# A change to a kernel

A Trainium2 kernel in raw Bass. Each change is traced through the code before it is run; then its result is given, and at the end why.

## The inputs

From the reference program:

~~~python
D_MODEL = 1024
BATCH = 1
SEQ = 256
DEPTH = 1
HEAD_DIM = 64
N_Q_HEADS = 8
N_KV_HEADS = 2
Q_PER_KV = N_Q_HEADS // N_KV_HEADS
ATTN_WIDTH = N_Q_HEADS * HEAD_DIM
KV_WIDTH = N_KV_HEADS * HEAD_DIM
WINDOW = 128
ATTN_BLOCK = WINDOW
ROPE_THETA = 10000.0
CONV_WIDTH = D_MODEL - ATTN_WIDTH
CONV_K = 3
IN_PROJ_WIDTH = ATTN_WIDTH + 2 * KV_WIDTH + 3 * CONV_WIDTH
SPLITS = (ATTN_WIDTH, ATTN_WIDTH + KV_WIDTH, ATTN_WIDTH + 2 * KV_WIDTH,
          ATTN_WIDTH + 2 * KV_WIDTH + CONV_WIDTH, ATTN_WIDTH + 2 * KV_WIDTH + 2 * CONV_WIDTH)
PEER_HEADS = 8
PEER_KEYS = 128
PEER_EXPERTS = PEER_KEYS * PEER_KEYS
PEER_TOPK = 16
PEER_QDIM = 256
PEER_HALF = PEER_QDIM // 2
PEER_CHUNK = 128
N_MOD = 6
EPS = 1e-6
NEG = -1e30
N_META = 16
S5_WIDTH = D_MODEL // 2
S5_GROUP = 16
S5_GROUPS = S5_WIDTH // S5_GROUP
S5_STATE = 64
DT_MIN = 1e-3
DT_MAX = 1e-1
M_HEADS = 4
M_DK = D_MODEL // 8
M_DV = D_MODEL // 4
M_QK_WIDTH = M_HEADS * M_DK
M_V_WIDTH = M_HEADS * M_DV
M_CHUNK = 64
def setup_inputs(seed=0):
    out = dict(first_inputs(seed))
    for name, value in second_inputs(seed + 1).items():
        if name != "x":
            out[name + "_2"] = value
    return out
def setup_inputs(seed=0):
    import zlib
    import numpy as np
    out = dict(_drawn_inputs(seed))
    spreads = {}
    factors = {'norm1_g': 6.857,
     'q_norm_g': 8.0,
     'k_norm_g': 8.0,
     'sinks': 64.0,
     'attn_out_g': 8.0,
     'conv_out_g': 8.0,
     'norm2_g': 8.0,
     'peer_wq': 3.906,
     'peer_subkeys': 3.933,
     'peer_u': 4.337,
     'peer_v': 3.873,
     'qk_conv_b_2': 8.0,
     's5_lambda_re_2': 64.0,
     's5_lambda_im_2': 58.248,
     's5_log_dt_2': 60.952,
     's5_b_re_2': 64.0,
     's5_b_im_2': 64.0,
     's5_c_re_2': 64.0,
     's5_c_im_2': 64.0,
     'm_norm_g_2': 7.803,
     'ln1_b_2': 2.681,
     'b_up_2': 4.607,
     'ln2_b_2': 2.759}
    for name, (base, spread) in spreads.items():
        noise = np.random.default_rng([zlib.crc32(name.encode()), seed]).standard_normal(out[name].shape)
        drawn = base * np.exp(spread * noise) if base else spread * noise
        out[name] = __import__('jax').numpy.asarray(drawn.astype(out[name].dtype))
    for name, factor in factors.items():
        out[name] = (out[name] * factor).astype(out[name].dtype)
    return out
~~~

## The kernel

This version passes the check below. Parts that the changes do not touch are left out, as marked.

~~~python
from contextlib import ExitStack
import math
import numpy as np
import concourse.bass as bass
from concourse import mybir
ALU = mybir.AluOpType
ACT = mybir.ActivationFunctionType
F32 = mybir.dt.float32
U32 = mybir.dt.uint32
I32 = mybir.dt.int32
X = mybir.AxisListType.X
P = 128
D = 1024
# ... lines 14 to 18 left out
HD = 64
NQ, NKV = 8, 2
QPK = NQ // NKV
AW = NQ * HD
QKW = (NQ + NKV) * HD
# ... lines 24 to 44 left out
GW = 12
# ... lines 46 to 95 left out
    def add(name, w, c, n, k0=0, kt=KD, gs=(), last=None):
# ... lines 97 to 99 left out
    def ada(lo, hi, summed=True):
# ... lines 101 to 112 left out
    ada(5, 6, summed=False)
    conv(2, "cu")
    groups[-1] += [("ada", 5)]
    ada(8, 9, summed=False)
# ... lines 117 to 125 left out
    ada(11, 12, summed=False)
# ... lines 127 to 207 left out
def build(nc, T, out):
    with ExitStack() as ctx:
# ... lines 210 to 213 left out
        def over(ap, axis, n):
            ap = ap.unsqueeze(axis)
            shape = list(ap.shape)
            shape[axis] = n
            return ap.broadcast_to(shape)
# ... lines 219 to 224 left out
        G = sb("gathered", [P, GW * D])
        vec = sb("vectors", [P, 4 * D])
        pack = sb("pack", [P, PACK_W])
        ident = sb("ident", [P, P])
        ones = sb("ones", [P, P])
        mask = sb("mask", [P, 2, P])
# ... lines 231 to 236 left out
        rope_t = sb("rope_t", [P, 4, TT, HD // 2])
        inv_freq = sb("inv_freq", [P, HD // 2])
# ... lines 239 to 246 left out
        st = sb("stats", [P, 96])
        pos_i = sb("pos_i", [P, TT], I32)
        w_gates = sb("w_gates", [P, 2 * MH * KD + 32 + MH])
        gate_rows = w_gates[:, 2 * MH * KD:]
        b_if = sb("b_if", [MH, 2])
        s5_dt = sb("s5_log_dt", [P, SI])
        s5_mag = sb("s5_mag", [P, SI])
        s5_th = sb("s5_theta", [P, SI])
        col2 = sb("mlstm_cols", [P, 52])
        psum = ctx.enter_context(nc.psum_tensor("psum", [P, 8, 512], F32))
        def pk(name):
            a, b = PACK_AT[name]
            return pack[:, a:b]
        hp = G[:, 0:1032].rearrange("p (m n) -> p m n", m=CT)
# ... lines 261 to 266 stand in the diff
        slots = {_s: ring[:, _s, :] for _s in range(RING)}
        slots.update({RING: G[:, 8192:12288], SCRATCH: wk[:, 4096:8192]})
        out_parts = [modr[:, 512 * _k:512 * (_k + 1)] for _k in range(4)]
        out_parts += [hbuf[:, 1, 512 * _k:512 * (_k + 1)] for _k in range(2)]
        out_parts += [vec[:, 512 * _k:512 * (_k + 1)] for _k in range(2)]
        spare_u = uT[:, :, :].rearrange("p m n -> p (m n)")
        def query_part(k, lo, hi):
            if k < 2:
                return spare_u[:, 512 * k + lo:512 * k + hi]
            if k < 4:
                return hbuf[:, 0, 512 * (k - 2) + lo:512 * (k - 2) + hi]
            if k < 6:
                return vec[:, 2816 + 512 * (k - 4) + lo:2816 + 512 * (k - 4) + hi]
            if k < 7:
# ... lines 281 to 283 left out
            return mask[:, :, :].rearrange("p b n -> p (b n)")[:, lo - 256:hi - 256]
        cy = uT[:, :, 0:SEQ]
        kT = wk[:, 3840:4096]
# ... lines 287 to 291 left out
        rp = wk[:, 2304:3584].rearrange("p (n a b) -> p n a b", n=2, b=HD // 2)
        A1, A2, attn_g = vec[:, 0:D], vec[:, D:2 * D], vec[:, 2 * D:2 * D + AW]
        qg, kg = vec[:, 2560:2624], vec[:, 2624:2688]
        sinks = vec[:, 2688:2696]
# ... lines 296 to 312 left out
        rows = G[:, :].rearrange("p (s n) -> p s n", s=NU + NV)
# ... lines 314 to 325 left out
        turn_b = [mask[:, :, :].rearrange("p b (i n) -> p (b i) n", n=16),
# ... lines 327 to 339 left out
        vtok = G[:, 0:3 * MH * (DV + 1)].rearrange("p (t h n) -> p t h n", t=3, h=MH)
# ... lines 341 to 343 left out
        otok = G[:, 3084:5132].rearrange("p (t n) -> p t n", t=TT)
        gs = G[:, 5132:7180].rearrange("p (t n) -> p t n", t=TT)
        gm = G[:, GM_END - 2048:GM_END].rearrange("p (t n) -> p t n", t=TT)
        qkT = G[:, GM_END:GM_END + 8 * LEN].rearrange("p (m n) -> p m n", m=8)
        row_b = G[0:MH, 11404:12220].rearrange("p (s n) -> p s n", s=3)
# ... lines 349 to 353 left out
        for _lo in (GM_END - 2 * QW, GM_END):
            s5_tables.append(tuple(G[:, _lo + QW * i:_lo + QW * (i + 1)].rearrange("p (i n) -> p i n", i=4)
# ... lines 356 to 364 left out
        fin = G[:, 0:2048].rearrange("p (t n) -> p t n", t=TT)
        ff_sum = G[:, 2048:10240].rearrange("p (c s g n) -> p c s g n", c=8, s=4, g=2)
        first_kept, common = G[:, 10240:10752], G[:, 10752:11264]
        x_sum = G[:, 0:2048].rearrange("p (s g n) -> p s g n", s=4, g=4)
        up_first, up_common = (G[:, 11264 + 256 * _i:11520 + 256 * _i].rearrange("p (m n) -> p m n", m=2)
# ... lines 370 to 378 left out
        turned = sem("turned")
# ... lines 380 to 383 left out
        def flag(name):
            if name not in S_:
                S_[name] = sem(name)
            return S_[name]
        def group_wait(eng, name, i):
            g = (name, i)
            eng.wait_ge(bank_full[GROUP_BANK[g]], GROUP_USE[g] + 1)
        def bank_of(name, i):
            return psum[:, GROUP_BANK[(name, i)], :]
        def read_out(ins, name, i):
            ins.then_inc(bank_free[GROUP_BANK[(name, i)]], 1)
        block = ctx.enter_context(nc.Block())
        ss, sd, rs = (st[:, 2 * i:2 * i + 2] for i in range(3))
# ... lines 397 to 402 stand in the diff
        hrs = col2[:, 44:52]
        hbn = wk[:, 7168:7216].rearrange("p (a s) -> p a s", s=6)
        hmv = wk[:, 7216:7232].rearrange("p (a s) -> p a s", s=2)
        css = wk[:, 3584:3840]
        lr, th, thk, thc, mag, cosv, sinv, lbr, lbi, fr, fi, n2, ta, tb, ts_ = (
            s5c[:, i, :] for i in range(15))
# ... lines 409 to 416 stand in the diff
        for e in sorted(SCORE_AT):
            if min(x for x in SCORE_AT if x > TURN_H2) == e:
                turns += [("h2", 1, q) for q in range(2)]
            turns += [("sc", t, b) for b, t in SCORE_AT[e]]
        turns += [("ln0", i, 0) for i in range(4)]
        turns += [("meta", 0, q) for q in range(2)]
        turns += [("h0", 0, q) for q in range(2)] + [("bd", c, 0) for c in range(2)] + [("vm", 0, 0)]
        turns += [("h0", 1, q) for q in range(2)] + [("if", 0, 0), ("if", 1, 0)]
        turns += [("vm", 1, 0)]
        turns += [("ga", 0, 0)]
        for nm in ("hm", "mix", "hb"):
            turns += [(nm, t, q) for t in range(TT) for q in range(2)]
        turn_no = {u: n for n, u in enumerate(turns)}
        def turn_bank(*u):
            return psum[:, 4 + turn_no[u] % 2, :]
        def turn_wait(eng, *u):
            eng.wait_ge(turned, turn_no[u] + 1)
        def turn_read_wait(eng, *u):
            eng.wait_ge(turn_read, turn_no[u] + 1)
# ... lines 436 to 447 left out
        def _(sp):
            for c, (_, w, k0, kt, col, n) in enumerate(CHUNKS):
# ... lines 450 to 457 left out
                if c == LATE_QUERY:
                    sp.wait_ge(flag("conv_merged"), 2)
                    sp.wait_ge(flag("S_shifted"), 4)
# ... lines 461 to 478 left out
                if c == GATE_FILL:
                    turn_read_wait(sp, "sc", TT - 1, 3)
# ... lines 481 to 520 left out
        def _(pool):
            pool.memset(ident[:, :], 0.0)
            pool.memset(ones[:, :], 1.0)
            pool.memset(mask[:, :, :], 0.0)
# ... lines 525 to 530 left out
            for j in range(HD // 2):
                pool.memset(inv_freq[:, j:j + 1], float(np.float32(THETA) ** np.float32(-2.0 * j / HD)))
            pool.drain()
            pool.affine_select(out=ident[:, :], in_=ident[:, :], compare_op=ALU.not_equal, fill=1.0,
                               base=0, pattern=[[-1, P]], channel_multiplier=1)
            pool.affine_select(out=mask[:, 0, :], in_=mask[:, 0, :], compare_op=ALU.is_gt, fill=NEG,
                               base=0, pattern=[[1, P]], channel_multiplier=-1)
            pool.affine_select(out=mask[:, 1, :], in_=mask[:, 1, :], compare_op=ALU.is_ge, fill=NEG,
# ... lines 539 to 546 left out
            pool.tensor_tensor(meta_rows[:, :], ident[:, 0:32], ident[:, 32:64], ALU.add)
            for j in (2, 3):
                pool.drain()
                pool.tensor_tensor(meta_rows[:, :], meta_rows[:, :], ident[:, 32 * j:32 * j + 32],
# ... lines 551 to 606 left out
        def _(pe):
            used = [0]
            w_out = [None, None]
            def begin_turn(*u):
                if turn_no[u] >= 2:
                    pe.wait_ge(turn_read, turn_no[u] - 1)
                return turn_bank(*u)
            def transpose_tile(name, t, src, rows_=P, ready=None, parts=(0, 1)):
                for q in parts:
                    bank = begin_turn(name, t, q)
                    if ready and q == parts[0]:
                        pe.wait_ge(*ready)
                    for j in range(4):
                        k = 4 * q + j
                        last = pe.transpose(bank[:, j * rows_:(j + 1) * rows_],
                                            src[:, k * P:(k + 1) * P], ident[0:rows_, 0:rows_])
                    last.then_inc(turned, 1)
# ... lines 624 to 656 left out
            def ada(i, w=None):
                bank = begin_turn("ada", i, 0)
# ... lines 659 to 665 left out
                last.then_inc(turned, 1)
            def ada_sum(i):
                turn_read_wait(pe, "ada", i, 0)
# ... lines 669 to 683 left out
            def tile_by_tile(name, src, ready, products, turn=None, before=None):
# ... lines 685 to 691 left out
                for t in range(TT):
# ... lines 693 to 696 left out
                    turn_read_wait(pe, name, t, units - 1 if t else 0)
                    for j, (nm, index, n) in enumerate(products):
                        if t == 0:
                            w[j] = next_chunk()
                        second = (lambda: turn_read_wait(pe, name, 0, units - 1)) if t == 0 and j == 0 else None
# ... lines 702 to 706 left out
            def first_chunk(name, ready, nm):
                w = next_chunk()
                transpose_tile(name, 0, hbuf[:, 0, :], ready=(flag(ready), 1))
                turn_read_wait(pe, name, 0, 0)
                for t in range(TT):
                    lo, hi = t * P, (t + 1) * P
                    for m in range(4):
# ... lines 714 to 716 left out
                        for k in range(KD):
                            if t == 0 and m == 0 and k == KD // 2:
                                turn_read_wait(pe, name, 0, 1)
# ... lines 720 to 725 left out
                    if t == 0:
                        turn_read_wait(pe, name, 1, 1)
            def turn_h1(t, q):
                bank = begin_turn("h1", t, q)
                pe.wait_ge(flag("h1_ready"), TT * q + t + 1)
                for j in range(4):
                    k = 4 * q + j
                    last = pe.transpose(bank[:, j * P:(j + 1) * P], hbuf[:, t, k * P:(k + 1) * P],
                                        ident[:, :])
                last.then_inc(turned, 1)
            def half_product(name, t, w, q, n):
# ... lines 737 to 739 left out
                turn_read_wait(pe, "h1", t, q)
# ... lines 741 to 745 left out
            def keep_warm(n):
                for _ in range(n):
                    pe.matmul(psum[:, 7, 0:P], ident[:, :], ident[:, :], start=True, stop=True)
# ... lines 749 to 779 left out
            def turn_rotated(t):
                pe.wait_ge(flag("rope_done"), t + 1)
                bank = begin_turn("qT", t, 0)
                for j in range(QPK):
                    last = pe.transpose(bank[:, j * P:(j + 1) * P],
                                        qkr[:, t, j * P:(j + 1) * P], ident[:, :])
                last.then_inc(turned, 1)
                bank = begin_turn("kT", t, 0)
                pe.transpose(bank[:, 0:P], qkr[:, t, AW:QKW], ident[:, :]).then_inc(turned, 1)
            def unit_scores(unit):
                t, s = unit // NKV, unit % NKV
                nk = P * (t + 1)
                if unit:
                    pe.wait_ge(flag("O_read"), unit)
                turn_read_wait(pe, "kT", t, 0)
                for j in range(QPK):
                    last = pe.matmul(psum[:, 6 + j // 2, (j % 2) * 256:(j % 2) * 256 + nk],
# ... lines 797 to 802 stand in the diff
                for b in range(t + 1):
                    bank = begin_turn("P", t, 2 * s + b)
                    for j in range(QPK):
                        last = pe.transpose(bank[:, j * P:(j + 1) * P],
                                            S[:, j, b * P:(b + 1) * P], ident[:, :])
                    last.then_inc(turned, 1)
            def unit_values(unit):
                t, s = unit // NKV, unit % NKV
                turn_read_wait(pe, "P", t, 2 * s + t)
                for j in range(QPK):
                    for b in range(t + 1):
                        last = pe.matmul(psum[:, 6, j * HD:(j + 1) * HD], pT[:, b, j, :],
                                         qkv[:, b, QKW + s * HD:QKW + (s + 1) * HD],
                                         start=(b == 0), stop=(b == t))
                last.then_inc(flag("O_full"), 1)
            def conv_in(nm, m, w):
                by_feature(nm, m, w, m, 0, SEQ)
            w = next_chunk(ADA_CHUNK[4] + 1)
            conv_in("cc", 0, w)
            conv_in("cc", 1, w)
# ... lines 823 to 841 stand in the diff
            row_total(5)
            unit_scores(2)
            conv_in("cb", 1, w)
            ada(9, next_chunk(ADA_CHUNK[9]))
            conv_in("cb", 2, w)
            unit_turn(2)
            conv_in("cb", 3, w)
            ada_sum(8)
            unit_values(2)
            bank = begin_turn("css", 0, 0)
            pe.wait_ge(flag("conv_sq"), 1)
            for m in range(CT):
                last = pe.matmul(bank[:, 0:SEQ], ones[:, :], hp[:, m, 0:SEQ],
                                 start=(m == 0), stop=(m == CT - 1))
            last.then_inc(turned, 1)
            unit_scores(3)
# ... lines 858 to 860 left out
            def turn_attention(t):
                bank = begin_turn("m", t, 0)
                pe.wait_ge(flag("attn_normed"), t + 1)
                for j in range(4):
                    last = pe.transpose(bank[:, j * P:(j + 1) * P], attn[:, t, j * P:(j + 1) * P],
                                        ident[:, :])
                last.then_inc(turned, 1)
            def score_step(b, t, name="sc", js=range(4)):
                bank = begin_turn(name, t, b)
# ... lines 870 to 873 left out
                last.then_inc(turned, 1)
# ... lines 875 to 888 left out
            turn_read_wait(pe, "m", 0, 0)
# ... lines 890 to 893 left out
            unit_turn(3)
            unit_values(3)
# ... lines 896 to 909 left out
            turn_read_wait(pe, "h2", 0, 0)
            wq_w = {0: next_chunk(QUERY[0])}
            group("wqa", 0, lambda k: wq_w[0](k, 0, P), lambda k: featT[:, k, 0:P], KD, P, P,
                  mid=lambda: turn_read_wait(pe, "h2", 0, 1))
# ... lines 914 to 921 left out
            turn_read_wait(pe, "m", 1, 0)
# ... lines 923 to 951 left out
            for e in range(EXPERTS):
# ... lines 953 to 964 left out
                if e == min(WQB_AT):
                    turn_read_wait(pe, "h2", 1, 1)
# ... lines 967 to 979 left out
                if e in GATE_SUM_AT:
# ... lines 981 to 983 left out
                    else:
                        turn_read_wait(pe, "ada", i, 0)
                    group("ada", i, lambda k: (ones if i in ROWS else quarter_rows)[:, :],
                          lambda k: gate_parts[i], 1, P, 512)
                if e in LN0_AT:
                    i = LN0_AT[e]
                    bank = begin_turn("ln0", i, 0)
                    if i == 0:
                        pe.wait_ge(flag("in_ln0"), 48)
                    pe.matmul(bank, ones[0:1, :], vec[0:1, 512 * i:512 * (i + 1)],
                              start=True, stop=True).then_inc(turned, 1)
            pe.wait_ge(flag("sum_read"), 1)
            for e in range(EXPERTS):
# ... lines 997 to 1002 left out
                if e == min(U0_AT):
                    turn_read_wait(pe, "h0", 0, 1)
# ... lines 1005 to 1021 left out
            for c in range(2):
                bank = begin_turn("bd", c, 0)
                for q in range(4):
                    last = pe.transpose(bank[:, q * P:(q + 1) * P], bd[:, c, q * P:(q + 1) * P],
                                        ident[:, :])
                last.then_inc(turned, 1)
            def meta_parts(n, w):
                bank = begin_turn("vm", n, 0)
# ... lines 1030 to 1033 left out
                last.then_inc(turned, 1)
            def meta_sum(n):
                turn_read_wait(pe, "vm", n, 0)
# ... lines 1037 to 1048 left out
            turn_read_wait(pe, "h0", 1, 0)
            def s5_in(q, c):
                if c == 0:
                    read_wait(pe, "u1", q)
                    if q == 0:
                        turn_read_wait(pe, "bd", 1, 0)
# ... lines 1055 to 1072 left out
            for m in range(4):
                by_feature("u1", m, in2_chunks["u"], m, lo1, hi1,
                           mid=(lambda: turn_read_wait(pe, "h0", 1, 1)) if m == 0 else None)
# ... lines 1076 to 1088 left out
            bank = begin_turn("if", 0, 0)
# ... lines 1090 to 1095 left out
            last.then_inc(turned, 1)
            meta_sum(0)
            s5_out(0)
            turn_read_wait(pe, "if", 0, 0)
            bank = begin_turn("if", 1, 0)
            pe.matmul(bank[0:32 + MH, 0:LEN], gate_rows, if_part, start=True,
                      stop=True).then_inc(turned, 1)
# ... lines 1103 to 1121 left out
            bank = begin_turn("ga", 0, 0)
            for h in range(MH):
                pe.matmul(bank[32 * h:32 * h + 32, MH - 1:MH], row_b[:, 0, 0:32], ident[0:MH, h:h + 1],
                          start=True, stop=True)
            for t in range(TT):
                lo = META + t * P
                pe.transpose(bank[:, MH * (1 + t):MH * (2 + t)], row_b[:, 0, lo:lo + P],
                             ident[0:MH, 0:MH])
                last = pe.transpose(bank[:, MH * (3 + t):MH * (4 + t)], row_b[:, 2, lo:lo + P],
                                    ident[0:MH, 0:MH])
            last.then_inc(turned, 1)
# ... lines 1133 to 1136 left out
            for h in range(MH):
                last = pe.matmul(psum[:, 6 + h // 2, (h % 2) * SEQ:(h % 2 + 1) * SEQ],
                                 ident[0:MH, h:h + 1].broadcast_to([MH, P]), row_b[:, 1, META:LEN],
# ... lines 1140 to 1172 left out
            def heads_pair(n):
# ... lines 1174 to 1176 left out
                elif n == 1:
                    turn_read_wait(pe, "ga", 0, 0)
# ... lines 1179 to 1283 left out
        def _(act):
# ... lines 1285 to 1291 left out
            load(qg, rowvec("q_norm_g", 0, HD), "in_vec")
            load(kg, rowvec("k_norm_g", 0, HD), "in_vec")
            load(sinks, rowvec("sinks", 0, NQ), "in_vec")
# ... lines 1295 to 1303 left out
            def read_turn(dst, src, *u, func=None, **kw):
                turn_wait(act, *u)
                ins = act.activation(dst, src, func, **kw) if func else act.copy(dst, src)
                ins.then_inc(turn_read, 1)
            def read_ada(i):
# ... lines 1309 to 1311 left out
                read_turn(ada_part[:, ADA_ORDER.index(i) % 2, :], turn_bank("ada", i, 0), "ada", i, 0)
# ... lines 1313 to 1319 left out
            def to_features(name, t, lo, width=P, parts=(0, 1)):
                for q in parts:
                    src = turn_bank(name, t, q)[:, 0:4 * width].rearrange("p (j n) -> p j n", j=4)
                    read_turn(featT[:, 4 * q:4 * q + 4, lo:lo + width], src, name, t, q)
# ... lines 1324 to 1328 left out
            for q in range(2):
                read_ada(2 + q)
                read_ada(q)
                for t in range(TT):
                    src = turn_bank("h1", t, q).rearrange("p (j n) -> p j n", j=4)
                    read_turn(featT[:, 4 * q:4 * q + 4, t * P:(t + 1) * P], src, "h1", t, q)
            def read_heads(t):
                read_group(qkv[:, t, 0:AW], "q1", t)
                read_group(qkv[:, t, AW:768], "kv1", t, n=256)
            def head_roots(t):
                act.wait_ge(flag("qk_ss"), t + 1)
                at = slice(10 * t, 10 * t + 10)
                root(qrs[:, at], qss[:, at], HD, eps_c, "qk_sd")
            def read_rotated(t):
                src = turn_bank("qT", t, 0).rearrange("p (j n) -> p j n", j=QPK)
                read_turn(qT[:, t, :, :], src, "qT", t, 0)
                read_turn(kT[:, t * P:(t + 1) * P], turn_bank("kT", t, 0)[:, 0:P], "kT", t, 0)
# ... lines 1346 to 1357 left out
            read_gate(0)
            read_gate(1)
            read_rotated(0)
            read_gate(2)
            def read_attention(t):
                src = turn_bank("m", t, 0).rearrange("p (j n) -> p j n", j=4)
                read_turn(featT[:, 0:4, t * P:(t + 1) * P], src, "m", t, 0)
            def unit_exp(unit):
                nk = P * (unit // NKV + 1)
                act.wait_ge(flag("S_shifted"), unit + 1)
                act.activation(S[:, :, 0:nk], S[:, :, 0:nk], ACT.Exp)
                act.activation(esink, esink, ACT.Exp).then_inc(flag("exp_done"), 1)
            def read_unit(unit):
                t, s = unit // NKV, unit % NKV
# ... lines 1372 to 1383 stand in the diff
            read_unit(2)
            read_turn(css, turn_bank("css", 0, 0)[:, 0:SEQ], "css", 0, 0, func=ACT.Sqrt,
                      scale=1.0 / CW, bias=eps_c)
            act.wait_ge(flag("attn_done"), 1)
            row_root(attn[:, 0, :], 0, junk_a[:, 0:AW], AW, "at_sd")
            read_ada(7)
            read_turn(gate_parts[10], turn_bank("ada", 10, 0), "ada", 10, 0)
            read_attention(0)
            read_ada(6)
            unit_exp(3)
            act.activation(st[:, 80:81], eps_c, ACT.Sqrt)
            def keep_rows(t):
                act.wait_ge(flag("h2_ready"), t + 2)
                act.copy(h2_rows[t], hbuf[:, t, :]).then_inc(flag("h2_kept"), 1)
            def read_scores(b, t, name="sc", lo=0, hi=4):
                src = turn_bank(name, t, b).rearrange("p (a k) -> p a k", a=4)
                read_turn(sc[:, t, b, lo:hi, :], src[:, lo:hi, :], name, t, b)
            def softmax_exp(n):
                act.wait_ge(flag("top_shifted"), n + 1)
                heads = top[:, n:n + 1, :] if n < 2 else top
                act.activation(heads, heads, ACT.Exp).then_inc(flag("top_exp"), 1)
# ... lines 1405 to 1407 left out
            act.activation(junk_n2[:, 0:512], xres[:, 0, 0:512], ACT.Square, accum_out=st[:, 81:82])
            act.drain()
            act.activation(st[:, 82:83], st[:, 81:82], ACT.Identity, scale=1.0 / D, bias=eps_c)
            read_unit(3)
# ... lines 1412 to 1414 left out
            root(sd[:, 0:1], ss[:, 0:1], D, st[:, 82:83], "n2_sd")
            to_features("h2", 0, 0)
            act.wait_ge(flag("attn_done"), 2)
            row_root(attn[:, 1, :], 1, junk_a[:, 0:AW], AW, "at_sd")
# ... lines 1419 to 1424 left out
            turn_read_wait(act, "sc", 0, 0)
            read_scores(0, 0, name="sch", lo=2, hi=4)
            softmax_exp(0)
            act.activation(st[:, 80:81], eps_c, ACT.Gelu_apprx_tanh)
# ... lines 1429 to 1434 left out
            def weigh_expert(e):
# ... lines 1436 to 1446 left out
                act.activation(diag[:, e % 8, :], ident[:, :], ACT.Copy,
# ... lines 1448 to 1463 left out
            for e in range(EXPERTS):
# ... lines 1465 to 1484 left out
                if e - 1 in LN0_AT:
                    i = LN0_AT[e - 1]
                    read_turn(vec[:, 512 * i:512 * (i + 1)], turn_bank("ln0", i, 0), "ln0", i, 0)
# ... lines 1488 to 1493 left out
            for e in range(EXPERTS):
# ... lines 1495 to 1515 left out
                if e == 76:
                    act.wait_ge(flag("in_dt"), 16)
                    act.activation(s5_dt[:, :], s5_dt[:, :], ACT.Exp).then_inc(flag("s5_dt_exp"), 1)
                if e == 94:
                    act.wait_ge(flag("s5_args"), 1)
                    act.activation(mag, lr, ACT.Exp)
# ... lines 1522 to 1525 left out
            for c in range(2):
                read_turn(bdT[:, c, :, :], turn_bank("bd", c, 0).rearrange("p (q n) -> p q n", q=4),
# ... lines 1528 to 1538 left out
            def read_meta_parts(n):
                if n:
                    group_wait(act, "v2", 3 * (n - 1))
                read_turn(meta_part, turn_bank("vm", n, 0), "vm", n, 0)
# ... lines 1543 to 1567 left out
            read_turn(if_part, turn_bank("if", 0, 0)[:, 0:LEN], "if", 0, 0)
            turn_wait(act, "if", 1, 0)
            act.activation(row_a[:, 0, :], turn_bank("if", 1, 0)[0:MH, 0:LEN], ACT.Identity, bias=b_if[:, 0:1])
            act.activation(row_a[:, 1, :], turn_bank("if", 1, 0)[32:32 + MH, 0:LEN], ACT.Identity,
# ... lines 1572 to 1577 left out
            turn_read_wait(act, "if", 1, 0)
            act.activation(row_a[:, 2, :], row_a[:, 1, :], ACT.Abs)
            act.drain()
            act.activation(row_a[:, 2, :], row_a[:, 2, :], ACT.Exp, scale=-1.0)
# ... lines 1582 to 1603 left out
            act.copy(gcol[:, MH - 1:5 * MH], turn_bank("ga", 0, 0)[:, MH - 1:5 * MH]).then_inc(turn_read, 1)
            act.drain()
            act.activation(enm, gcol[:, 3 * MH:5 * MH], ACT.Exp, scale=-1.0).then_inc(flag("enm"), 1)
# ... lines 1607 to 1614 left out
            act.activation(meta_PT, meta_PT, ACT.Exp)
            act.activation(PT[:, 1, :, :], PT[:, 1, :, :], ACT.Exp)
            act.activation(PT[:, 2, :, P:SEQ], PT[:, 2, :, P:SEQ], ACT.Exp).then_inc(flag("E_exp"), 1)
# ... lines 1618 to 1661 left out
        def _(dve):
            def tt(o, a, b, op):
                return dve.tensor_tensor(o, a, b, op)
# ... lines 1665 to 1668 left out
            def stt(o, a, s, b, op0=ALU.mult, op1=ALU.add):
                return dve.scalar_tensor_tensor(out=o, in0=a, scalar=s, in1=b, op0=op0, op1=op1)
            def reduced_rest(dst, k_f, quarter=0):
                stt(dst, k_f, -C2, dst)
                dve.drain()
                stt(dst, k_f, -C3, dst)
# ... lines 1675 to 1678 left out
            def reduce_angle(dst, ang, k_i, k_f, quarter=0):
# ... lines 1680 to 1683 left out
                stt(dst, k_f, -C1, ang)
                dve.drain()
                return reduced_rest(dst, k_f, quarter)
            def inverse_root(name, t, rows_=P):
                dve.wait_ge(flag(name + "_sd"), t + 1)
                dve.reciprocal(rs[0:rows_, t:t + 1], sd[0:rows_, t:t + 1])
# ... lines 1690 to 1692 left out
            dve.tensor_copy(st[:, 74:76], pos_i[:, :])
            dve.memset(hp[:, :, 0:2], 0.0)
            dve.drain()
            for t in range(TT):
                ts(rope_t[:, 2, t, :], inv_freq[:, :], st[:, 74 + t:75 + t])
# ... lines 1698 to 1714 left out
            for half in range(2):
                sl = slice(512 * half, 512 * (half + 1))
                group_wait(dve, "ada", 2 + half)
                read_out(stt(A1[:, sl], bank_of("ada", 2 + half), 1.0, A1[:, sl], ALU.add, ALU.mult),
                         "ada", 2 + half)
                dve.drain()
                for t in range(TT):
                    stt(hbuf[:, t, sl], xres[:, t, sl], rs[:, t:t + 1], A1[:, sl], ALU.mult, ALU.mult)
# ... lines 1723 to 1728 left out
            def row_sum(i, ks=range(KD)):
# ... lines 1730 to 1739 left out
                for k in ks:
# ... lines 1741 to 1743 left out
                    else:
                        last = stt(part, w[:, k, :], c_act[:, k:k + 1], part)
# ... lines 1746 to 1748 left out
            def modulated(t, gain, shift, name):
                stt(hbuf[:, t, :], xres[:, t, :], rs[:, t:t + 1], gain, ALU.mult, ALU.mult)
# ... lines 1751 to 1754 left out
            for t in range(TT):
# ... lines 1756 to 1758 left out
                sq = junk[:, QKW * t:QKW * (t + 1)]
                tt(sq, qkv[:, t, 0:QKW], qkv[:, t, 0:QKW], ALU.mult)
                dve.drain()
                dve.tensor_reduce(qss[:, at], sq.rearrange("p (h d) -> p h d", d=HD), X, ALU.add)
                dve.drain().then_inc(flag("qk_ss"), 1)
                dve.wait_ge(flag("qk_sd"), t + 1)
                dve.reciprocal(qrs[:, at], qrs[:, at])
                dve.drain()
                v = qkv[:, t, 0:QKW].rearrange("p (h d) -> p h d", d=HD)
                o = qkr[:, t, :].rearrange("p (h d) -> p h d", d=HD)
                tt(v, v, over(qrs[:, 10 * t:10 * t + 10], 2, HD), ALU.mult)
                dve.drain()
                tt(v[:, 0:NQ, :], v[:, 0:NQ, :], over(qg, 1, NQ), ALU.mult)
                tt(v[:, NQ:10, :], v[:, NQ:10, :], over(kg, 1, NKV), ALU.mult)
                dve.drain()
                x1, x2 = v[:, :, 0:32], v[:, :, 32:64]
                cos, sin = over(rope_t[:, 0, t, :], 1, 10), over(rope_t[:, 1, t, :], 1, 10)
# ... lines 1776 to 1780 left out
                oq = qkr[:, t, 0:AW].rearrange("p (j s d) -> p s j d", s=NKV, d=HD)
                for lo, at, op in ((0, 0, ALU.subtract), (32, 10, ALU.add)):
                    a, b = (rp[:, i, at:at + NQ, :].rearrange("p (s j) d -> p s j d", s=NKV)
                            for i in range(2))
                    tt(oq[:, :, :, lo:lo + 32], a, b, op)
                    tt(o[:, NQ:10, lo:lo + 32], rp[:, 0, at + NQ:at + 10, :],
                       rp[:, 1, at + NQ:at + 10, :], op)
# ... lines 1788 to 1793 left out
            def convolve():
# ... lines 1795 to 1797 left out
                for k in (1, 2):
                    dve.drain()
                    for m in range(CT):
                        stt(cy[:, m, :], hp[:, m, k:k + SEQ], w[:, k, m:m + 1], cy[:, m, :])
# ... lines 1802 to 1809 left out
            def merge_convolution(t):
                if t == 0:
                    turn_read_wait(dve, "css", 0, 0)
                cols = slice(t * P, (t + 1) * P)
                dve.reciprocal(css[:, cols], css[:, cols])
                dve.drain()
                for m in range(CT):
                    last = stt(featT[:, CT + m, cols], cy[:, m, cols], pk("conv_g")[:, m:m + 1],
                               css[:, cols], ALU.mult, ALU.mult)
                last.then_inc(flag("conv_merged"), 1)
            def attention_norm(t):
# ... lines 1821 to 1823 left out
                stt(attn[:, t, :], attn[:, t, :], rs[:, t:t + 1], attn_g, ALU.mult,
                    ALU.mult).then_inc(flag("attn_normed"), 1)
            def unit_softmax(unit):
                t, s = unit // NKV, unit % NKV
                nk = P * (t + 1)
                mk = mask[:, 1 - t:2, :].rearrange("p b k -> p (b k)")
                dve.wait_ge(flag("S_full"), unit + 1)
                sp4 = psum[:, 6:8, :].rearrange("p b (j k) -> p (b j) k", j=2)[:, :, 0:nk]
                Sv = S[:, :, 0:nk]
                stt(Sv, sp4, HD ** -0.5, over(mk, 1, QPK))
                dve.drain()
                dve.tensor_reduce(rmax, Sv, X, ALU.max)
                dve.drain()
                tt(rmax, rmax, sinks[:, 4 * s:4 * s + 4], ALU.max)
                dve.drain()
                tt(esink, sinks[:, 4 * s:4 * s + 4], rmax, ALU.subtract)
                tt(Sv, Sv, over(rmax, 2, nk), ALU.subtract).then_inc(flag("S_shifted"), 1)
            def unit_divide(unit):
                t, s = unit // NKV, unit % NKV
                dve.wait_ge(flag("exp_done"), unit + 1)
                dve.tensor_reduce(den4, S[:, :, 0:P * (t + 1)], X, ALU.add)
                dve.drain()
                tt(den4, den4, esink, ALU.add)
                dve.drain()
                dve.reciprocal(den4, den4)
            def unit_out(unit):
                t, s = unit // NKV, unit % NKV
                dve.drain()
                dve.wait_ge(flag("O_full"), unit + 1)
                tt(attn[:, t, 256 * s:256 * s + 256].rearrange("p (j d) -> p j d", j=QPK),
# ... lines 1854 to 1872 stand in the diff
            unit_divide(2)
            finish_convolution()
            unit_out(2)
            merge_convolution(0)
            attention_norm(0)
            merge_convolution(1)
            unit_softmax(3)
            add_mod(8)
            add_mod(9)
            dve.drain()
            stt(A2, scale2, 1.0, A2, ALU.add, ALU.mult).then_inc(flag("gain_2"), 1)
            unit_divide(3)
            def residual(t, n):
                i = TT * n + t
# ... lines 1887 to 1905 left out
            for half in (first, second):
                stt(hbuf[:, 0, half], hbuf[:, 0, half], rs[:, 0:1], shift2[:, half]).then_inc(flag("h2_ready"), 1)
            unit_out(3)
            dve.drain().then_inc(flag("attn_done"), 1)
            attention_norm(1)
            def route_piece(n, i):
# ... lines 1912 to 1915 left out
                scores = [turn_bank("sc", 0, 0)[:, KEYS * a:KEYS * (a + 1)] if n == 0 else sc[:, t, b, a, :]
                          for a in range(4)]
                hs, cols = slice(h0, h1), slice(TOPK * h0, TOPK * h1)
                if i == 0:
                    if n == 0:
                        turn_wait(dve, "sc", t, b)
                    else:
                        turn_read_wait(dve, "sch" if n == 1 else "sc", t, b)
# ... lines 1924 to 1928 left out
                elif i == 2:
                    if n == 0:
                        turn_read_wait(dve, "m", 1, 0)
# ... lines 1932 to 1941 left out
                elif i == 5:
                    v4 = vals.rearrange("p (h s) k -> p h s k", s=2)
                    c4 = cand.rearrange("p h (a b) -> p h a b", a=TOPK)
                    tt(c4[:, hs], over(v4[:, hs, 0, :], 3, TOPK), over(v4[:, hs, 1, :], 2, TOPK), ALU.add)
# ... lines 1946 to 1963 left out
                elif i == 11:
                    tt(top[:, hs, :], top[:, hs, :], over(rsm[:, h0:h1], 2, TOPK),
                       ALU.subtract).then_inc(flag("top_shifted"), 1)
# ... lines 1967 to 1971 left out
                elif i in (13, 16):
                    oh = onehot.rearrange("p (n a) -> p n a", a=TOPK)[:, cols, :]
                    tt(oh, over(ab_f[:, (i - 13) // 3, cols], 2, TOPK),
                       over(iota16[:, :], 1, TOPK * (h1 - h0)), ALU.is_equal)
                elif i in (14, 17):
                    oh4 = onehot.rearrange("p (h j a) -> p h j a", h=2, a=TOPK)[:, hs]
                    tt(oh4, oh4, over(ids_f[:, hs, (i - 14) // 3, :], 2, TOPK), ALU.mult)
                elif i in (15, 18):
                    oh = onehot.rearrange("p (n a) -> p n a", a=TOPK)[:, cols, :]
                    dve.tensor_reduce(pick[:, (i - 15) // 3, cols], oh, X, ALU.add)
                elif i == 19:
                    stt(expert_idx[:, r % 2, cols], pick[:, 0, cols], float(KEYS),
                        pick[:, 1, cols]).then_inc(flag("idx_ready"), 1)
                    dve.wait_ge(flag("top_exp"), n + 1)
                    dve.tensor_reduce(rsm[:, 2 + h0:2 + h1], top[:, hs, :], X, ALU.add)
                elif i == 20:
                    dve.reciprocal(rsm[:, 2 + h0:2 + h1], rsm[:, 2 + h0:2 + h1])
                elif i == 21:
                    tt(expert_gate[:, r % 2, cols].rearrange("p (h k) -> p h k", k=TOPK), top[:, hs, :],
                       over(rsm[:, 2 + h0:2 + h1], 2, TOPK), ALU.mult).then_inc(flag("gate_ready"), 1)
            def decode_first(lo, hi, width):
# ... lines 1993 to 1999 left out
                tt(oh, over(ab_f[:, :, lo:hi], 3, width), over(over(iota16[:, 0:width], 1, n), 1, 2), ALU.is_equal)
                dve.drain()
                tt(oh, oh, over(ids_f[:, 0, :, 0:width], 2, n), ALU.mult)
                dve.drain()
                dve.tensor_reduce(pick[:, :, lo:hi], oh, X, ALU.add)
                dve.drain()
                stt(expert_idx[:, 0, lo:hi], pick[:, 0, lo:hi], float(KEYS),
                    pick[:, 1, lo:hi]).then_inc(flag("idx_ready"), 1)
            def route_first_head():
# ... lines 2009 to 2013 left out
                stt(expert_idx[:, 0, 0:1], ids_f[:, 0, 0, 0:1], float(KEYS),
                    ids_f[:, 0, 1, 0:1]).then_inc(flag("idx_ready"), 1)
                tt(cand8, over(vals[:, 0, 0:8], 2, 8), over(vals[:, 1, 0:8], 1, 8), ALU.add)
# ... lines 2017 to 2034 left out
                tt(top[:, 0:1, :], top[:, 0:1, :], over(rsm[:, 0:1], 2, TOPK),
                   ALU.subtract).then_inc(flag("top_shifted"), 1)
                decode_first(8, TOPK, TOPK)
                dve.wait_ge(flag("top_exp"), 1)
                dve.tensor_reduce(rsm[:, 2:3], top[:, 0:1, :], X, ALU.add)
# ... lines 2040 to 2044 left out
            def second_head_piece(i):
# ... lines 2046 to 2049 left out
                elif i == 13:
                    tt(oh, over(ab_f[:, :, cols], 3, TOPK), over(over(iota16[:, :], 1, TOPK), 1, 2), ALU.is_equal)
                elif i == 14:
                    tt(oh, oh, over(ids_f[:, 1, :, :], 2, TOPK), ALU.mult)
                elif i == 15:
                    dve.tensor_reduce(pick[:, :, cols], oh, X, ALU.add)
# ... lines 2056 to 2090 left out
            def normalise(dst, src, t, g, b, name, ready=None, rows_=P, at=None):
                at = t if at is None else at
                dve.drain()
                stt(dst, src, mv[0:rows_, at, 0:1], g, ALU.subtract, ALU.mult)
                inverse_root(name, t, rows_)
                last = stt(dst, dst, rs[0:rows_, t:t + 1], b)
# ... lines 2097 to 2110 left out
            def first_tile_input(i):
                if i == 0:
                    tt(xres[:, 0, :], xres[:, 0, :], peer_out, ALU.add)
                elif i == 1:
                    turn_read_wait(dve, "ln0", 3, 0)
# ... lines 2116 to 2123 left out
                elif i == 4:
                    stt(xmeta, xmeta, mv[0:META, TT, 0:1], ln0_g[0:META, :], ALU.subtract, ALU.mult)
                elif i == 5:
                    stt(hbuf[:, 0, :], xres[:, 0, :], mv[:, 0, 0:1], ln0_g, ALU.subtract, ALU.mult)
                elif i == 6:
                    dve.wait_ge(flag("me_sd"), 1)
                    dve.reciprocal(rs[0:META, 1:2], sd[0:META, 1:2])
                    dve.wait_ge(flag("l0_sd"), 1)
                    dve.reciprocal(rs[:, 0:1], sd[:, 0:1])
                elif i == 7:
                    stt(xmeta, xmeta, rs[0:META, 1:2], ln0_b[0:META, :]).then_inc(flag("meta_ready"), 1)
                elif i == 8:
                    stt(hbuf[:, 0, :], hbuf[:, 0, :], rs[:, 0:1], ln0_b).then_inc(flag("h0_ready"), 1)
# ... lines 2137 to 2401 left out
            stt(meta_PT, psum[:, 6, 0:SEQ], DK ** -0.5, meta_PT, ALU.mult, ALU.mult).then_inc(flag("st_read"), 1)
            n = 1
            for b in (1, 2):
                lo = (b - 1) * P
                for hh in range(2):
# ... lines 2407 to 2409 left out
                    stt(dst, src, DK ** -0.5, dst, ALU.mult, ALU.mult).then_inc(flag("st_read"), 1)
# ... lines 2411 to 2419 left out
            tt(vals_of[:, 1:3], vals_of[:, 1:3], over(v_bias, 1, TT), ALU.add).then_inc(flag("v_ready"), 1)
# ... lines 2421 to 2488 left out
            def sum_columns(n):
# ... lines 2490 to 2501 left out
                tt(s4, a12, s2, ALU.subtract).then_inc(flag("up_summed"), 1)
            def sum_feats():
                turn_read_wait(dve, "hb", 1, 1)
# ... lines 2505 to 2512 left out
                tt(t4, t2, b21, ALU.subtract).then_inc(flag("x_summed"), 1)
# ... lines 2514 to 2528 left out
            def mix_last(n):
# ... lines 2530 to 2535 left out
                tt(c21, c21, up_product(n, 4), ALU.subtract).then_inc(flag("up_mixed"), 1)
            def sum_tokens(n):
# ... lines 2538 to 2546 left out
                tt(s4, a12, s2, ALU.subtract).then_inc(flag("ff_summed"), 1)
            def sum_weights(n):
# ... lines 2549 to 2562 left out
                tt(t4, t2, b21, ALU.subtract).then_inc(flag("down_summed"), 1)
# ... lines 2564 to 2664 left out
~~~

## The check

Each version is built for the chip and then run in the instruction-level simulator with its race detector on. The run must end, and the outputs must be finite and agree with the reference within bounds. A version can fail by a data race, a semaphore race, a deadlock, NaN or inf, wrong values, a read of memory that it has not written, or a refusal by the build. The simulator fills memory that was never written with NaN and refuses most reads of bytes that still belong to an earlier tile.

## Change 1, to the kernel above

~~~diff
--- before.py
+++ after.py
@@ -261,6 +261,7 @@
         qkv = G[:, 1032:2568].rearrange("p (t n) -> p t n", t=TT)
         qkr = G[:, 2568:3848].rearrange("p (t n) -> p t n", t=TT)
         S = G[:, 3848:4872].rearrange("p (j k) -> p j k", j=QPK)
+        S8 = G[:, 3848:4872].rearrange("p (a k) -> p a k", a=NQ)
         pT = G[:, 4872:5896].rearrange("p (b j q) -> p b j q", b=2, j=QPK)
         qT = G[:, 5896:6920].rearrange("p (t j q) -> p t j q", t=TT, j=QPK)
         attn = G[:, 6920:7944].rearrange("p (t n) -> p t n", t=TT)
@@ -397,6 +398,7 @@
         qss, qrs = st[:, 12:32], st[:, 32:52]
         rmax, esink, den4 = st[:, 52:56], st[:, 56:60], st[:, 60:64]
         c_act = st[:, 64:72]
+        pair_max, pair_sink, pair_den = (st[:, 12 + 8 * i:20 + 8 * i] for i in range(3))
         eps_c, ln_eps_c = st[:, 72:73], st[:, 73:74]
         gcol = col2[:, 0:20]
         enm, dens, rden = col2[:, 20:28], col2[:, 28:36], col2[:, 36:44]
@@ -409,8 +411,8 @@
         turns = []
         for q in range(2):
             turns += [("ada", 2 + q, 0), ("ada", q, 0)] + [("h1", t, q) for t in range(TT)]
-        turns += [("qT", 0, 0), ("kT", 0, 0), ("P", 0, 0)]
-        turns += [("qT", 1, 0), ("kT", 1, 0), ("P", 0, 2), ("ada", 8, 0), ("ada", 9, 0)]
+        turns += [("qT", 0, 0), ("kT", 0, 0), ("P", 0, 0), ("P", 0, 2)]
+        turns += [("qT", 1, 0), ("kT", 1, 0), ("ada", 8, 0), ("ada", 9, 0)]
         turns += [("P", 1, 0), ("P", 1, 1), ("css", 0, 0), ("ada", 7, 0), ("ada", 10, 0), ("m", 0, 0)]
         turns += [("ada", 6, 0), ("P", 1, 2), ("P", 1, 3)] + [("h2", 0, q) for q in range(2)]
         turns += [("m", 1, 0), ("sc", 0, 0), ("sch", 0, 0), ("sc", 0, 1)]
@@ -797,6 +799,28 @@
                                      qT[64 * s:64 * s + 64, t, j, :], kT[64 * s:64 * s + 64, 0:nk],
                                      start=True, stop=True)
                 last.then_inc(flag("S_full"), 1)
+            def pair_scores():
+                turn_read_wait(pe, "kT", 0, 0)
+                for j in range(QPK):
+                    for s in range(NKV):
+                        last = pe.matmul(psum[:, 6 + s, j * P:(j + 1) * P], qT[64 * s:64 * s + 64, 0, j, :],
+                                         kT[64 * s:64 * s + 64, 0:P], start=True, stop=True)
+                last.then_inc(flag("S_full"), 2)
+            def pair_turn():
+                pe.wait_ge(flag("exp_done"), 2)
+                for s in range(NKV):
+                    bank = begin_turn("P", 0, 2 * s)
+                    for j in range(QPK):
+                        last = pe.transpose(bank[:, j * P:(j + 1) * P], S8[:, QPK * s + j, :], ident[:, :])
+                    last.then_inc(turned, 1)
+            def pair_values():
+                for s in range(NKV):
+                    turn_read_wait(pe, "P", 0, 2 * s)
+                    for j in range(QPK):
+                        at = (QPK * s + j) * HD
+                        last = pe.matmul(psum[:, 6, at:at + HD], pT[:, s, j, :],
+                                         qkv[:, 0, QKW + s * HD:QKW + (s + 1) * HD], start=True, stop=True)
+                last.then_inc(flag("O_full"), 2)
             def unit_turn(unit):
                 t, s = unit // NKV, unit % NKV
                 pe.wait_ge(flag("exp_done"), unit + 1)
@@ -823,19 +847,16 @@
             turn_rotated(0)
             row_total(4)
             conv_in("cc", 2, w)
-            unit_scores(0)
+            pair_scores()
             conv_in("cc", 3, w)
-            unit_turn(0)
             w = next_chunk(ADA_CHUNK[5] + 1)
             conv_in("cu", 0, w)
-            unit_values(0)
+            pair_turn()
             conv_in("cu", 1, w)
+            pair_values()
             turn_rotated(1)
-            unit_scores(1)
             conv_in("cu", 2, w)
-            unit_turn(1)
             conv_in("cu", 3, w)
-            unit_values(1)
             ada(8, next_chunk(ADA_CHUNK[8]))
             w = next_chunk(ADA_CHUNK[8] + 1)
             conv_in("cb", 0, w)
@@ -1372,12 +1393,14 @@
                 for b in range(t + 1):
                     src = turn_bank("P", t, 2 * s + b).rearrange("p (j n) -> p j n", j=QPK)
                     read_turn(pT[:, b, :, :], src, "P", t, 2 * s + b)
-            unit_exp(0)
+            act.wait_ge(flag("S_shifted"), 2)
+            act.activation(S8, S8, ACT.Exp)
+            act.activation(pair_sink, pair_sink, ACT.Exp).then_inc(flag("exp_done"), 2)
             read_gate(3)
-            read_unit(0)
+            for s in range(NKV):
+                src = turn_bank("P", 0, 2 * s).rearrange("p (j n) -> p j n", j=QPK)
+                read_turn(pT[:, s, :, :], src, "P", 0, 2 * s)
             read_rotated(1)
-            unit_exp(1)
-            read_unit(1)
             read_ada(8)
             read_ada(9)
             unit_exp(2)
@@ -1854,19 +1877,40 @@
                    psum[:, 6, 0:256].rearrange("p (j d) -> p j d", j=QPK),
                    over(den4, 2, HD), ALU.mult).then_inc(flag("O_read"), 1)
                 turn_read_wait(dve, "P", t, 2 * s + t)
+            def pair_softmax():
+                dve.wait_ge(flag("S_full"), 2)
+                sp8 = psum[:, 6:8, :].rearrange("p b (j k) -> p (b j) k", j=QPK)
+                stt(S8, sp8, HD ** -0.5, over(mask[:, 1, :], 1, NQ))
+                dve.drain()
+                dve.tensor_reduce(pair_max, S8, X, ALU.max)
+                dve.drain()
+                tt(pair_max, pair_max, sinks, ALU.max)
+                dve.drain()
+                tt(pair_sink, sinks, pair_max, ALU.subtract)
+                tt(S8, S8, over(pair_max, 2, P), ALU.subtract).then_inc(flag("S_shifted"), 2)
+            def pair_divide():
+                dve.wait_ge(flag("exp_done"), 2)
+                dve.tensor_reduce(pair_den, S8, X, ALU.add)
+                dve.drain()
+                tt(pair_den, pair_den, pair_sink, ALU.add)
+                dve.drain()
+                dve.reciprocal(pair_den, pair_den)
+            def pair_out():
+                dve.drain()
+                dve.wait_ge(flag("O_full"), 2)
+                tt(attn[:, 0, :].rearrange("p (a d) -> p a d", a=NQ), psum[:, 6, :].rearrange("p (a d) -> p a d", a=NQ),
+                   over(pair_den, 2, HD), ALU.mult).then_inc(flag("O_read"), 2)
+                turn_read_wait(dve, "P", 0, 2)
             add_mod(4)
-            unit_softmax(0)
-            unit_divide(0)
+            pair_softmax()
+            pair_divide()
             row_sum(5)
             gate_convolution(0)
-            unit_out(0)
             gate_convolution(1)
-            unit_softmax(1)
-            unit_divide(1)
+            pair_out()
+            dve.drain().then_inc(flag("attn_done"), 1)
             gate_convolution(2)
             gate_convolution(3)
-            unit_out(1)
-            dve.drain().then_inc(flag("attn_done"), 1)
             convolve()
             add_mod(5)
             unit_softmax(2)
~~~

### Trace

**Step 1. Hunks in order.**
- `S8`: an `[P, 8, 128]` view of `G[:, 3848:4872]`, the bytes of `S`.
- `pair_max`, `pair_sink`, `pair_den`: `st` columns 12:20, 20:28, 28:36, over `qss` (12:32) and the start of `qrs` (32:52).
- `turns`: `("P",0,2)` moves ahead of `("qT",1,0)`, `("kT",1,0)`.
- PE functions `pair_scores`, `pair_turn`, `pair_values`: banks 6 and 7, the two turn banks, `S_full`/`O_full` by 2.
- PE schedule: units 0 and 1 replaced by the pair functions, placed among the `cc` and `cu` products.
- ACT: one exp over `S8`, one over `pair_sink`, `exp_done` by 2, then two reads into `pT[:, s]`.
- DVE: `pair_softmax`, `pair_divide`, `pair_out`; `attn_done` moves ahead of `gate_convolution(2)`.

**Step 2. Turn numbering.** Eight turns come first (0 to 7). Then qT0=8, kT0=9, P(0,0)=10, P(0,2)=11, qT1=12, kT1=13, ada8=14, ada9=15, P(1,0)=16. Before the change these were also eight entries, so later numbers stand.

PE calls `turn_rotated(0)` (8, 9), `pair_turn()` (10, 11), `turn_rotated(1)` (12, 13), `ada(8)` (14), `ada(9)` (15). ACT reads `read_rotated(0)`, the two P reads, `read_rotated(1)`, `read_ada(8)`, `read_ada(9)`. Both follow the list. `begin_turn` for 11 waits `turn_read` >= 10, which is the reads of 0 to 9; bank 4 + 11%2 = 5 was last turn 9. For 12 it waits 11, so P(0,0) was read out of bank 4. The numbering agrees on both engines.

**Step 3. Do the scores land at the heads the softmax expects?** `psum[:, 6 + s, j * P:(j + 1) * P]` puts head (s, j) in bank 6+s at columns 128j; the last ends at 512, one full bank. `sp8` is `"p b (j k) -> p (b j) k", j=QPK`, so a = 4s + j. Bank stride 512 equals 4 times 128, so the merged dim is regular. `sinks` was indexed `4 * s + j`, the same a. The mask for t=0 was `mask[:, 1:2, :]`, now `mask[:, 1, :]` repeated 8 times. Shapes are all [128, 8, 128], with one PSUM input and one SBUF input, which is legal for VectorE.

**Step 4. Alternating row tiles.** Operands start at partitions 0 and 64, so consecutive matmuls can overlap in the array. The Trainium skill's PSUM page forbids two row tiles in one bank at once. Here s=0 always targets bank 6 and s=1 bank 7, so the two row tiles never share one. Each product is a single `start=True` matmul on its own columns; clearing the bank's bits disturbs no open accumulation. The increment rides on (j=3, s=1); the TensorE page says matmuls complete in program order, so all eight are covered.

**Step 5. Counts.** `S_full`: 2 from the pair, then unit 2 makes 3, and `unit_softmax(2)` waits 3. `S_shifted`: ACT waits 2, `unit_exp(2)` waits 3, SP's wait for 4 is met after unit 3. `exp_done`: 2, then 3 for `unit_turn(2)` and `unit_divide(2)`. `O_full`: 2, then `unit_out(2)` waits 3. `O_read`: 2, and `unit_scores(2)` waits 2. `attn_done`: still one increment, after `pair_out` and a drain. Each increment is one writer's step from 0 to 2, so no wait can be met halfway. Is an increment of 2 on a compute instruction legal? The skill's main page says compute semaphores step by 1, and no printed passing line shows a 2; the DMA increments of 16 show that the increment value is an argument. That is a small open risk at build.

**Step 6. Statistics columns.** Could `qss`/`qrs` still be needed? The DVE loop over t ends each trip after `dve.wait_ge(flag("qk_sd"), t + 1)`, the reciprocal and `tt(v, v, over(qrs...))`, followed by drains. After t=1 ACT has finished its root, and DVE's own uses are earlier in its program, with drains between. That loop stands before `pair_softmax()`. `rmax`, `esink`, `den4` begin at 52 and `c_act` at 64, untouched by 12:36. The three new views are disjoint. First writers: `pair_max` by `tensor_reduce`, `pair_sink` by the subtraction, `pair_den` by `tensor_reduce`; none is read earlier. Any hidden user of columns 12:36 in this span is not printed.

**Step 7. DVE and ACT hazards.** Within `pair_softmax` a drain lies between every producer and reader: S8, max, max with sinks, subtraction. The last two operations both read `pair_max` and write different bytes; the one with the increment is last. ACT's `pair_sink` exp carries `exp_done` after the S8 exp, and ScalarE's queue is strict FIFO. `pair_divide` has drains between its steps; `pair_out` begins with a drain before using the reciprocal.

**Step 8. PSUM bank 6 reuse.** `pair_values` writes bank 6 at (4s+j)·64, 0 through 511. It waits `turn_read` for P(0,0), whose read follows the transposes, which wait `exp_done` >= 2, after `S_shifted`, which is DVE's last step after reading `sp8`. DVE therefore no longer reads the bank. The next writer, `unit_scores(2)`, waits `O_read` 2 from `pair_out`. No keep-warm call lies in the printed stretch.

**Step 9. pT and S reuse.** `pT[:, s, :, :]` uses both b slots for the two KV heads; `pair_values` reads `pT[:, s, j, :]` after each head's own wait. The next ACT write into `pT` is `read_unit(2)`, which waits for turn 16, issued on PE after `pair_values`, so completed after it. `S` is next written by `unit_softmax(2)`; DVE has passed `turn_read_wait(dve, "P", 0, 2)`, so the transposes out of `S8` are done. V columns are `QKW + s*HD`, token tile 0, as before.

**Step 10. Deadlock?** PE: cc2, pair scores, cc3, cu0, `pair_turn`, cu1, `pair_values`, `turn_rotated(1)`, cu2, cu3. ACT: `read_gate(2)`, exps, `read_gate(3)`, P reads. If `read_gate(i)` reads cc i (its body is left out), cc2 precedes the scores and cc3 precedes `pair_turn`, so ACT always advances. DVE: `row_sum(5)`, gate 0, gate 1, then `pair_out`. Gate 1 needs cu1, which PE issues before `pair_values`; cu1 does not await O. Gates 2 and 3 come after `pair_out`, while PE reaches cu2 without needing `O_read`. Had gate 2 stood before `pair_out`, it would also be served. PE's `row_total(5)` needs `row_sum(5)`, which DVE finishes earlier. No cycle appears; exact group banks are left out.

**Step 11. Output.** `attn[:, 0, :]` as 8 by 64 receives head a at 64a; the old target was 256s + 64j, identical. `over(pair_den, 2, HD)` is [128, 8, 64]. ACT's `attn_done` wait for 1 follows all 512 columns.

**Step 12. Weighing.** No fault is found. The riskiest access is `pair_den` over `qrs` columns, closed by `dve.wait_ge(flag("qk_sd"), t + 1)` and the later drains; the reuse of bank 6 is closed by the `exp_done` and `O_read` chain. What remains is the increment of 2 and hidden users of `st`. The forecast is that the version passes.

Verdict before the run: it passes the check (chance of passing: 88 in 100).

### Result

The version failed with a data race.

~~~text
RaceCondition: Single-core race (core 0)
READ(gathered) without proper synchronization with prior op WRITE(gathered) which is DVE instruction #88, but this READ is only synchronized with DVE instructions through #87.
Prior Instruction I-8291 : DVE TensorTensor wait:S[bank_full3]>=3 out=[dt.float32@gathered_set+518:[[12288, 128], [1, 256]]] in=[dt.float32@gathered_set+518:[[12288, 128], [1, 256]], dt.float32@psum_set+1536:[[4096, 128], [1, 256]]] op=AluOpType.mult  update:S[bank_free3]++1
Current Instruction I-8297 : DVE TensorScalarPtr out=[dt.float32@uT_set+544:[[1088, 128], [1, 256]]] in=[dt.float32@gathered_set+516:[[12288, 128], [1, 256]], dt.float32@pack_set+10:[[144, 128], [1, 1]]] op0=AluOpType.mult reverse0=False op1=AluOpType.bypass reverse1=False apply_transpose=False is_tensor_scalar_addr=False is_scalar_tensor_tensor=False is_tensor_tensor_scan=False negate_second_output=False 
~~~

## Trying a fix

The message says that a DVE read at `gathered` offset 516 is ordered only through DVE instruction #87, while #88, the multiply into 518, is still unordered. `hp` has four rows of 1032/4 = 258 columns, so 516 starts row 2 and 518 is its column 2. The write is thus `gate_convolution(2)`; the read, with output in `uT`, is likely the first product in `convolve()`. Before the change, `unit_out(1)` opened with a drain after all four gates, and the `attn_done` drain followed. The change moves both drains, now around `pair_out()`, before gates 2 and 3. Gates 0 and 1 are still covered; gates 2 and 3 meet `convolve()` directly. The repair must supply a drain after gate 3. Placed there, one drain covers both rows and leaves `attn_done` early.

~~~diff
--- before.py
+++ after.py
@@ -1912,4 +1912,5 @@
             gate_convolution(2)
             gate_convolution(3)
+            dve.drain()
             convolve()
             add_mod(5)
~~~

The new drain finishes the writes of `hp` rows 2 and 3 before `convolve()` reads either, while rows 0 and 1 remain covered by the drain that opens `pair_out()`. It adds no semaphore, count or storage and waits only for earlier DVE work, so no new deadlock arises. The remaining risk is a second race that this one hid, perhaps a hidden user of the reused `st` columns; the printed chains for `S`, `pT` and bank 6 hold. Chance of passing: 91 in 100.

The patched version passed the check.

The run confirms that the added `dve.drain()` removes the reported race and that no later check fails; the patched version was not run on a chip. The patch cures the fault and keeps the paired units and the early `attn_done`. The repair did not have to be a drain, as the try said: a wait on a semaphore that the multiplies raise on completion would also have ordered the reads. That row 3 was exposed too rests on the left-out start of `convolve`; no message named it.

## Why change 1 failed

The deciding rule, from the Trainium skill's VectorE page, is that the per-op pipeline flush does not make a same-engine read-after-write safe. The PSUM page says that a drain waits until the engine is idle.

Chip harm is unclear: the stale reads were measured between consecutive ops, and one intervening op removed them; here `gate_convolution(3)` likely intervenes.

The trace in hindsight. Step 1 recorded that "`attn_done` moves ahead of `gate_convolution(2)`", but no step asked what the removed drains protected at their old place. Step 7 checked drains only inside the pair functions, and Step 10 treated gates 2 and 3 as a deadlock question alone. The new neighbours `gate_convolution(3)` and `convolve()` were never examined.

The printed code showed enough to raise the question, though the body of `gate_convolution` and the start of `convolve` are left out: the diff deletes `unit_out(1)` and the following drain directly above `convolve()`, and `convolve` reads `hp[:, m, k:k + SEQ]`, with its visible `dve.drain()` only inside `for k in (1, 2)`.

Step 5's doubt about an increment of 2 is settled: the version built and ran into a later check, and the patched version keeps those increments and passes. Step 12's "No fault is found" falls with the missed pair, and so do its list of what remains and its forecast.

To carry over. When a VectorE block that contains drains is moved or deleted, check each writer and reader that its old position separated; a read of bytes written by an earlier VectorE instruction needs, between the two, a drain or a wait that covers the writer's completion.
